# A change to a kernel

A Trainium2 kernel in raw Bass. Each change is traced through the code before it is run; then its result is given, and at the end why.

## The inputs

From the reference program:

~~~python
D_MODEL = 1024
BATCH = 1
SEQ = 256
DEPTH = 1
DEC_BATCH = 8
DEC_SEQ = 8
PAST_LEN = 2048
PAGE_SIZE = 128
HGRN_HEADS = 4
HGRN_DK = 128
HGRN_DV = 128
GLA_HEADS = 4
GLA_DK = 64
GLA_DV = 128
GLA_GATE_RANK = 16
GLA_GATE_NORMALIZER = 16.0
CHUNK = 16
N_EXPERTS = 32
TOP_K = 4
D_FF = D_MODEL
SWIGLU_LIMIT = 7.0
SWIGLU_ALPHA = 1.702
EPS = 1e-6
HK = HGRN_HEADS * HGRN_DK
HV = HGRN_HEADS * HGRN_DV
GK = GLA_HEADS * GLA_DK
GV = GLA_HEADS * GLA_DV
SPLITS = (HK, HK, HV, HV, GK, GK, GV, GLA_GATE_RANK, GV, D_MODEL, D_MODEL)
P_TOTAL = HK + HK + HV + HV + GK + GK + GV + GLA_GATE_RANK + GV + D_MODEL + D_MODEL
kernel_name = "hgrn2_gla_gated_merge_moe_adaln_step"
_drawn_inputs = setup_inputs
def setup_inputs(seed: int = 0) -> dict:
    key = jax.random.key(seed)
    ks = jax.random.split(key, 32)
    def nrm(k, shape, s):
        return jax.random.normal(k, shape, jnp.float32) * s
    D = D_MODEL
    return {
        "x_prompt": nrm(ks[0], (BATCH, SEQ, D), 1.0),
        "x_sample": nrm(ks[1], (DEC_BATCH, DEC_SEQ, D), 1.0),
        "c_prompt": nrm(ks[2], (BATCH, D), 1.0),
        "c_sample": nrm(ks[3], (DEC_BATCH, D), 1.0),
        "state_hgrn": nrm(ks[4], (DEPTH, DEC_BATCH, HGRN_HEADS, HGRN_DK, HGRN_DV), 0.1),
        "state_gla": nrm(ks[5], (DEPTH, DEC_BATCH, GLA_HEADS, GLA_DK, GLA_DV), 0.1),
        "ada_w": nrm(ks[6], (DEPTH, D, 6 * D), 0.5 * D ** -0.5),
        "ada_b": nrm(ks[7], (DEPTH, 6 * D), 0.01),
        "norm1_g": 1.0 + nrm(ks[8], (DEPTH, D), 0.02),
        "norm2_g": 1.0 + nrm(ks[9], (DEPTH, D), 0.02),
        "w_in": nrm(ks[10], (DEPTH, D, P_TOTAL), D ** -0.5),
        "hgrn_lb": 1.0 + nrm(ks[11], (DEPTH + 1, HK), 0.1),
        "hgrn_norm_g": 1.0 + nrm(ks[12], (DEPTH, HGRN_DV), 0.02),
        "gla_gate_w2": nrm(ks[13], (DEPTH, GLA_GATE_RANK, GK), GLA_GATE_RANK ** -0.5),
        "gla_gate_b": nrm(ks[14], (DEPTH, GK), 0.01),
        "gla_norm_g": 1.0 + nrm(ks[15], (DEPTH, GLA_DV), 0.02),
        "w_branch_h": nrm(ks[16], (DEPTH, HV, D), HV ** -0.5),
        "w_branch_g": nrm(ks[17], (DEPTH, GV, D), GV ** -0.5),
        "w_out": nrm(ks[18], (DEPTH, D, D), D ** -0.5),
        "router_w": nrm(ks[19], (DEPTH, D, N_EXPERTS), D ** -0.5),
        "router_b": nrm(ks[20], (DEPTH, N_EXPERTS), 0.01),
        "exp_w_gu": nrm(ks[21], (DEPTH, N_EXPERTS, D, 2 * D_FF), D ** -0.5),
        "exp_b_gu": nrm(ks[22], (DEPTH, N_EXPERTS, 2 * D_FF), 0.01),
        "exp_w_dn": nrm(ks[23], (DEPTH, N_EXPERTS, D_FF, D), D_FF ** -0.5),
        "exp_b_dn": nrm(ks[24], (DEPTH, N_EXPERTS, D), 0.01),
        "final_g": 1.0 + nrm(ks[25], (D,), 0.02),
    }
def setup_inputs(seed=0):
    import zlib
    import numpy as np
    out = dict(_drawn_inputs(seed))
    spreads = {}
    factors = {'norm2_g': 3.266,
     'hgrn_norm_g': 8.0,
     'gla_gate_b': 8.0,
     'gla_norm_g': 8.0,
     'router_b': 5.639,
     'exp_b_gu': 8.0,
     'exp_b_dn': 61.337,
     'final_g': 7.611}
    for name, (base, spread) in spreads.items():
        noise = np.random.default_rng([zlib.crc32(name.encode()), seed]).standard_normal(out[name].shape)
        drawn = base * np.exp(spread * noise) if base else spread * noise
        out[name] = __import__('jax').numpy.asarray(drawn.astype(out[name].dtype))
    for name, factor in factors.items():
        out[name] = (out[name] * factor).astype(out[name].dtype)
    return out
~~~

## The kernel

This version passes the check below. Parts that the changes do not touch are left out, as marked.

~~~python
from contextlib import ExitStack
import numpy as np
import concourse.bass as bass
from concourse import mybir
F32 = mybir.dt.float32
BF16 = mybir.dt.bfloat16
I32 = mybir.dt.int32
ACT = mybir.ActivationFunctionType
ALU = mybir.AluOpType
AX = mybir.AxisListType.X
ds = bass.ds
P = 128
D = 1024
DC = D // P
TP, NSEQ, TSQ = 256, 8, 8
T = TP + NSEQ * TSQ
TILES = [(0, 128), (128, 128), (256, 64)]
NROW = 1 + NSEQ
H = 4
RANK = 16
E = 32
TOPK = 4
CAP = 32
CH = 32
NCH = TP // CH
MAXEXTRA = TOPK * T // CAP
NI = E + MAXEXTRA + 1
NTHR = -(-T // CAP)
EPS = 1e-6
ROOT_SCALE = 1.0 / 32.0
LIMIT, ALPHA = 7.0, 1.702
GATE_NORM = 16.0
CLAMP = 40.0
NSLOT, SLOT = 12, 2048
NAHEAD = 8
GRP = P // CAP
HALF = D // GRP
LATE0 = 4808
ARENA = 21200
QT = T // 4
REC_BANKS = (0, 1, 2, 3, 4)
CONST_COLS = {}
def _constants():
    cols = []
    def put(name, a):
        b = np.zeros((P, a.shape[1]), np.float32)
        b[:a.shape[0]] = a
        CONST_COLS[name] = (sum(c.shape[1] for c in cols), a.shape[1])
        cols.append(b)
    i = np.arange(P)
    put("ident", np.eye(P))
    put("before", (i[:, None] < i[None, :]).astype(np.float32))
    put("mask_prompt", ((i[:, None] <= i[None, :]) & (i[:, None] // CH == i[None, :] // CH)).astype(np.float32))
    j = np.arange(NSEQ * TSQ)
    put("mask_sample", ((j[:, None] <= j[None, :]) & (j[:, None] // TSQ == j[None, :] // TSQ)).astype(np.float32))
    t = np.arange(T)
    first = np.where(t < TP, t % CH == 0, t % TSQ == 0)
    put("carry", np.tile(np.where(first, 0.0, 1.0), (P, 1)))
    put("seq", (j[:, None] // TSQ % 4 == np.arange(4)[None, :]).astype(np.float32))
    put("chunk", (i[:, None] // CH % 2 == np.arange(2)[None, :]).astype(np.float32))
    put("slot_no", np.tile(np.arange(P) % CAP, (P, 1)))
    put("item_no", np.tile(np.arange(NI), (P, 1)))
    e = np.arange(E)
    put("thr", np.tile(np.concatenate([[-1.0], CAP * np.arange(1, NTHR)]), (P, 1)))
# ... lines 65 to 67 left out
    put("rank_at", np.tile(rank_at, (E, 1)))
# ... lines 69 to 72 left out
    put("head_col", np.tile((np.arange(96 + P) == 96).astype(np.float32), (P, 1)))
    return np.concatenate(cols, 1)
CONSTS = _constants()
NCONST = CONSTS.shape[1]
VEC = {"ada_b": (0, 48), "norm1": (48, 8), "norm2": (56, 8), "final": (64, 8), "lb": (72, 8),
       "hgain": (80, 1), "ggain": (81, 1), "gla_b": (82, 2)}
NVEC = 84
GROUPS = [
# ... lines 81 to 88 left out
FILL = {(0, "a"): ["gq0"], (0, "b"): ["gq1"], (0, "c0"): ["gk0"],
# ... lines 90 to 94 left out
TOK = [f"tok{p}{q}" for q in range(2) for p in range(3)]
def _turns():
    def owned(names):
        return [(n, "s" if n[:2] in ("hi", "gv", "hf", "ma", "mb", "to", "ss") or n in ("logits", "lsh") or n[:-1] == "ada" else "v") for n in names]
    def blocks(g):
        return [b[0] for b in GROUPS[g][2]]
    first = ["ss1", "ada0", "adaT0"] + blocks(0) + ["ada1"] + blocks(1) + ["adaT1", "ada2", "adaT2"]
    out = [(n, o, (6 - (len(first) - 1 - i)) % 7) for i, (n, o) in enumerate(owned(first))]
    out += [(n, o, 5 + i % 2) for i, (n, o) in enumerate(owned(sum((FILL[k] for k in FILL if k[0] < 4), [])))]
    out += [(n, o, bank) for (n, o), bank in zip(owned(blocks(4)[:6]), (5, 6, 0, 1, 2, 3))]
# ... lines 105 to 115 left out
TURNS = _turns()
TURN = {name: n for n, (name, _, _) in enumerate(TURNS)}
def taken_count(n):
    return sum(1 for _, o, _ in TURNS[:n + 1] if o == TURNS[n][1])
def slot_plan():
    plan, used = [], 0
    last = [g[2][-1][0] for g in GROUPS]
# ... lines 123 to 133 left out
NPRE = len(PLAN)
GROUP_SLOT = [8, 20, 32, 36, 40, 44]
IT_SLOTS = 12
NLEAD = 3
SLOT0 = NPRE % NSLOT
def build(nc, a):
    ctx = ExitStack()
    with ctx:
        def sb(name, shape, dt=F32):
            return ctx.enter_context(nc.sbuf_tensor(name, shape, dt))
        def sem(name):
            return ctx.enter_context(nc.semaphore(name))
# ... lines 146 to 153 left out
        ones = sb("ones", [P, P])
        itemtab = sb("itemtab", [1, 2 * E + 1], I32)
        lbt = sb("lbt", [P, 3, H])
        big = arena[:, 0:6 * H * T]
        spot = [6 * H * T]
        def early(n):
            spot[0] += n
            assert spot[0] <= ARENA
            return arena[:, spot[0] - n:spot[0]]
# ... lines 163 to 176 left out
        def late(s):
            return arena[:, LATE0 + s * SLOT:LATE0 + (s + 1) * SLOT]
# ... lines 179 to 186 left out
        def cut(at, n):
            return bigv[:, at:at + n]
        HT = H * T
        def units(ap, n):
            return ap.rearrange("p (u t) -> p u t", u=n)
# ... lines 192 to 202 left out
        def C(name, rows=P):
            at, n = CONST_COLS[name]
            return consts[0:rows, at:at + n]
        def V(name):
            at, n = VEC[name]
            return vec[:, at:at + n]
        off = [0]
        def take(n):
            off[0] += n
            assert off[0] <= LATE0
            return arena[:, off[0] - n:off[0]]
        Sel = take(3 * CAP).rearrange("p (a j) -> p a j", a=3)
        SelW = take(3 * P).rearrange("p (a j) -> p a j", a=3)
        SelWT = take(T)
        gtok, h2g = take(HALF), take(HALF)
        gbuf, ubuf, sbuf_, actb = (take(HALF) for _ in range(4))
        OHI, ohi_from = take(NI), take(NI)
        assert off[0] <= 2 * HT
        off[0] = 2 * HT
        bgu = take(1024).bitcast(BF16)
        bdn = take(HALF)
        actT, dng = take(HALF), take(HALF)
        posI = take(3 * NI).rearrange("p (a i) -> p a i", a=3)
        wI = take(3 * NI).rearrange("p (a i) -> p a i", a=3)
        bsel = take(CAP // 2).bitcast(BF16)
        yacc = gates
# ... lines 229 to 231 left out
        def rtake(n, k=3):
            roff[0] += n * k
            assert roff[0] <= 6 * T
            return rt[:, roff[0] - n * k:roff[0]].rearrange("p (a e) -> p a e", a=k)
# ... lines 236 to 248 left out
        startrep = rtake(P, 1)
        frow = rtake(NI, 1)
        lower = ctx.enter_context(nc.psum_tensor("bank0", [P, 4, 512], F32))
        upper = ctx.enter_context(nc.psum_tensor("bank4", [P, 4, 512], F32))
        banks = [lower[:, g, :] for g in range(4)] + [upper[:, g, :] for g in range(4)]
# ... lines 254 to 289 left out
        selw_ready, selw_flipped, selw_copied = sem("selw_ready"), sem("selw_flipped"), sem("selw_copied")
        act_flipped, act_copied, dn_ready, dn_copied = sem("act_flipped"), sem("act_copied"), sem("dn_ready"), sem("dn_copied")
        scattered, summed = sem("scattered"), sem("summed")
        x3sq_ready, ss3_ready, scale3_ready, root3_ready, y_ready = (sem("x3sq_ready"), sem("ss3_ready"), sem("scale3_ready"),
# ... lines 294 to 297 left out
            def __init__(self, eng, sem_):
                self.eng, self.sem, self.n, self.base = eng, sem_, 0, 0
            def then_wait(self, ins):
                ins.then_inc(self.sem, 1)
                self.n += 1
                self.eng.wait_ge(self.sem, self.base + self.n)
        def wait_taken(eng, n):
            owner = TURNS[n][1]
            eng.wait_ge(taken[owner], taken_count(n))
        def bank_of(name):
            return banks[TURNS[TURN[name]][2]]
        def wait_filled(eng, name):
            eng.wait_ge(turn_filled, TURN[name] + 1)
        def landed(eng, n):
            eng.wait_ge(slot_landed[n % NSLOT], 16 * (n // NSLOT + 1))
        def item_slot(s):
            return (SLOT0 + s) % NSLOT
        def item_landed_count(s):
            return 16 * ((NPRE + s) // NSLOT + 1)
        def item_buffer(s, odd):
            return late(s) if odd and s < NAHEAD else ring[:, item_slot(s), :]
        def pair(n):
            return ring[:, n % NSLOT, :].rearrange("p (k c) -> p k c", k=2)
        HEADS = [(0, u, 0, u, 0, 128) for u in range(4)] + [(1, u, hh, 4 + 2 * u + hh, 64 * hh, 64)
                                                             for u in range(2) for hh in range(2)]
        UNITS = [(b, u) for b in range(2) for u in range(br[b]["n"])]
        FIRSTHEAD = [0, 1, 2, 3, 4, 6]
        def chunk_state(c):
            at = (c // 4 * 2 + c % 2) * P
            return banks[3 + c % 4 // 2][:, at:at + P]
        SCATTER = [4, 5, 6, 7, 0, 1, 2, 3]
        FEATURES = [2 * (n % GRP) + n // GRP for n in range(DC)]
        @block.sync
        def _(sp):
            n = 0
            def wait_slot(m):
                if m >= NSLOT:
                    kind, val = PLAN[m - NSLOT]
                    sp.wait_ge(slot_used if kind == "used" else turn_filled, val)
            def stream(src, dst):
                nonlocal n
                wait_slot(n)
                sp.dma_start(dst, src).then_inc(slot_landed[n % NSLOT], 16)
                n += 1
            def ada(i):
                for k in range(DC):
                    stream(a["ada_w"][0, k * P:(k + 1) * P, i * SLOT:(i + 1) * SLOT], ring[:, n % NSLOT, :])
            def w_in(gi):
                c0, w, _ = GROUPS[gi]
                assert n == GROUP_SLOT[gi]
                for s in range(4):
                    stream(a["w_in"][0, 2 * s * P:(2 * s + 2) * P, c0:c0 + w].rearrange("(k p) c -> p k c", p=P),
                           pair(n)[:, :, 0:w])
# ... lines 351 to 361 left out
            def load(e, s, odd):
                if s < DC:
                    src = a["exp_w_gu"][0, ds(e, 1), s * P:(s + 1) * P, :].rearrange("a p c -> p (a c)")
                    dst = item_buffer(s, odd)
                else:
                    k = 2 * (s - DC)
                    src = a["exp_w_dn"][0, ds(e, 1), k * P:(k + 2) * P, :].rearrange("a (k p) c -> p (a k) c", p=P)
                    dst = pair(item_slot(s))
                sp.dma_start(dst, src).then_inc(late_landed[s] if odd and s < NAHEAD else slot_landed[item_slot(s)], 16)
            def wait_read(s, last):
                if s == 7:
                    sp.wait_ge(gu_ready, last + 1)
                elif s == 11:
                    sp.wait_ge(dn_ready, last + 1)
                else:
                    sp.wait_ge(slot_used, last * 10 + (USED0 + (s if s < 7 else s - 1) + 1))
            def loads(e, slots, odd, last):
                for s in slots:
                    wait_read(s, last)
                    load(e, s, odd)
            def step_on(place, odd):
                last = last_item(place - 2)
                e = expert_at(place)
                loads(e, range(0, NLEAD), odd, last)
                loads(expert_at(place - 1), range(DC, IT_SLOTS), odd, last)
                loads(e, range(NLEAD, DC), odd, last)
            def expert_at(place):
                at = slice(place + E + 1, place + E + 2) if isinstance(place, int) else ds(place + (E + 1), 1)
                return sp.value_load(itemtab[0:1, at], min_val=0, max_val=E - 1)
            def last_item(e):
                at = slice(e + 1, e + 2) if isinstance(e, int) else ds(e + 1, 1)
                return sp.value_load(itemtab[0:1, at], min_val=1, max_val=NI - 1) - 1
            for s in range(IT_SLOTS):
                wait_slot(NPRE + s)
# ... lines 396 to 406 left out
            for s in range(6, NAHEAD):
                load(1, s, True)
            with sp.Fori(1, E // 2) as pairs:
                step_on(pairs * 2, False)
                step_on(pairs * 2 + 1, True)
# ... lines 412 to 417 left out
        def _(pool):
            def load_state(ui):
                b, u = UNITS[ui]
                buf = S0[:, ui % 2, :, :]
                if b == 0:
                    src = a["state_hgrn"][0, :, u, :, :].rearrange("b k v -> k b v")
                    pool.dma_start(buf, src).then_inc(state_landed[ui % 2], 16)
                else:
                    for hh in range(2):
                        src = a["state_gla"][0, :, 2 * u + hh, :, :].rearrange("b k v -> k b v")
                        pool.dma_start(buf[64 * hh:64 * hh + 64, :, :], src).then_inc(state_landed[ui % 2], 16)
# ... lines 429 to 462 left out
            for g in range(GRP):
                pool.dma_start(bdn[CAP * g:CAP * g + E, :], a["exp_b_dn"][0, :, g * HALF:(g + 1) * HALF])\
                    .then_inc(bdn_landed, 16)
        @block.tensor
        def _(pe):
            mm = nc.tensor.matmul
            ident = C("ident")
            slot = [0]
            def open_turn(name):
                n = TURN[name]
                bank = TURNS[n][2]
                last = [m for m in range(n) if TURNS[m][2] == bank]
                if last:
                    wait_taken(pe, last[-1])
                return banks[bank]
            def ada(i, between=None):
                b = open_turn(f"ada{i}")
                for k in range(DC):
                    if k == 4 and between:
                        between()
                    landed(pe, slot[0])
                    for g in range(4):
                        last = mm(b[32 * g:32 * g + 32, :], cpad[:, k, :], ring[:, slot[0] % NSLOT, g * 512:(g + 1) * 512],
                                  start=(k == 0), stop=(k == DC - 1))
                    last.then_inc(slot_used if k < DC - 1 else turn_filled, 1)
                    slot[0] += 1
            def ada_flip(i):
                b = open_turn(f"adaT{i}")
                wait_taken(pe, TURN[f"ada{i}"])
                for j in range(4):
                    last = nc.tensor.transpose(b[:, j * P:(j + 1) * P], modsb[:, j * P:(j + 1) * P], ident)
                last.then_inc(turn_filled, 1)
            def input_squares():
                pe.wait_ge(ones_set, 1)
                pe.wait_ge(xsq_summed, 1)
                b = open_turn("ss1")
                mm(b[:, 0:T], ones[:, :], hT[:, 0, :], start=True, stop=True).then_inc(turn_filled, 1)
# ... lines 500 to 539 left out
            def group(gi):
                for name, _, _ in GROUPS[gi][2]:
                    z_block(name)
            def fill(ui, place):
                for name in FILL.get((ui, place), []):
                    z_block(name)
# ... lines 546 to 551 left out
            def wait_rec_banks(upto):
                for o in "vs":
                    last = [n for n in range(upto) if TURNS[n][1] == o and TURNS[n][2] in REC_BANKS]
                    wait_taken(pe, last[-1])
            def wait_all_turns():
                for o in "vs":
                    pe.wait_ge(taken[o], sum(1 for _, x, _ in TURNS if x == o))
            bATT, bKD, bO, bU = banks[0], banks[1], banks[2], banks[3:5]
            def recurrence(bi):
                pe.wait_ge(ops_ready, bi + 1)
                pe.wait_ge(pads_set, 1)
                for ui, (b, u) in enumerate(UNITS):
# ... lines 564 to 569 left out
                    for p, (t0, tn) in enumerate(TILES):
                        last = nc.tensor.transpose(bKD[0:tn, p * P:(p + 1) * P], o["kd"][:, u, t0:t0 + tn], ident)
                    last.then_inc(kd_flipped, 1)
                    for (_, _, hh, n, p0, dk) in heads:
# ... lines 574 to 627 left out
            def spread_norms(half):
                pe.wait_ge(norms_done, half + 1)
                for g in range(4):
                    b = open_turn(f"nrm{4 * half + g}")
                    mm(b[:, 0:T], ident[CH * g:CH * g + CH, CH * g:CH * g + 1].broadcast_to([CH, P]),
                       small[CH * g:CH * g + CH, 0:T], start=True, stop=True, tile_position=(CH * g, 0))\
                        .then_inc(turn_filled, 1)
# ... lines 635 to 651 left out
            def branch(bi, f):
                s0 = slot[0]
                b = open_turn(f"{('bh', 'bg')[bi]}{f}")
                for k in range(H):
                    ins = mm(b[:, 0:T], pair(s0 + k // 2)[:, k % 2, f * P:(f + 1) * P], gates[:, 4 * bi + k, :],
                             start=(k == 0), stop=(k == H - 1))
                    if k == H - 1:
                        ins.then_inc(turn_filled, 1)
                    elif f == DC - 1 and k == 1:
                        ins.then_inc(slot_used, 1)
                if f == DC - 1:
                    slot[0] += 2
# ... lines 664 to 676 left out
            def raw_logits(f):
                pe.wait_ge(u_scaled, f + 1)
                ins = mm(banks[7][0:E, 0:T], rw[:, f, :], hT[:, f, :], start=(f == 0), stop=(f == DC - 1))
                if f == DC - 1:
                    ins.then_inc(turn_filled, 1)
            def quarter_sums(b, src, start, stop):
                for g in range(4):
                    ins = mm(b[CH * g:CH * g + CH, 0:QT], ones[:, 0:CH], src[:, g * QT:(g + 1) * QT], start=start, stop=stop,
                             tile_position=(0, CH * g))
                return ins
# ... lines 687 to 718 left out
            for g in range(4):
                b = open_turn(f"spread{g}")
                mm(b[:, 0:QT], ident[CH * g:CH * g + CH, CH * g:CH * g + 1].broadcast_to([CH, P]), r4[CH * g:CH * g + CH, :],
                   start=True, stop=True, tile_position=(CH * g, 0)).then_inc(turn_filled, 1)
            wait_taken(pe, TURN["lsh"])
# ... lines 724 to 729 left out
            for p, (t0, tn) in enumerate(TILES):
                last = mm(b[0:tn, p * E:(p + 1) * E], logT[:, t0:t0 + tn], ident[0:E, 0:E], start=False, stop=True,
                          skip_group_check=True)
            last.then_inc(turn_filled, 1)
            for q in range(2):
                for p, (t0, tn) in enumerate(TILES):
                    b = open_turn(f"tok{p}{q}")
                    for j in range(4):
                        if p == 0:
                            pe.wait_ge(h2_ready, 4 * q + j + 1)
                            pe.wait_ge(h2_samples, 4 * q + j + 1)
                        last = nc.tensor.transpose(b[0:tn, j * P:(j + 1) * P], hT[:, 4 * q + j, t0:t0 + tn], ident)
                    last.then_inc(turn_filled, 1)
            pe.wait_ge(sel_routed, 1)
# ... lines 744 to 751 left out
            def chunk(k):
                at = (k % 2) * P + (k // 2) * CAP
                return slice(at, at + CAP)
            def part(g):
                return slice(CAP * g, CAP * g + CAP)
            def columns(g):
                return slice(HALF * g, HALF * g + HALF)
            def gather(j):
                pe.wait_ge(sel_ready, j + 1)
                for p in range(3):
                    for g in range(GRP):
                        last = mm(banks[0][part(g), 0:HALF], Sel[:, p, :], h2tok[:, p, columns(g)],
                                  start=(p == 0), stop=(p == 2), tile_position=(0, CAP * g))
                last.then_inc(gathered, 1)
            def flip_gathered(j):
                pe.wait_ge(gtok_copied, j + 1)
                for x in range(2):
                    last = nc.tensor.transpose(banks[0][:, HALF + x * P:HALF + (x + 1) * P], gtok[:, x * P:(x + 1) * P], ident)
                last.then_inc(gtok_flipped, 1)
            def scatter(i, x):
                pe.wait_ge(summed, i * 2 + (x + 1))
                for g in range(GRP):
                    last = mm(upper[:, g, 0:T], dng[part(g), x * P:(x + 1) * P], SelWT[part(g), :],
                              start=True, stop=True, tile_position=(CAP * g, 0))
                last.then_inc(scattered, 1)
            def flip_weights(j):
                pe.wait_ge(selw_ready, j + 1)
                for p, (t0, tn) in enumerate(TILES):
                    last = nc.tensor.transpose(banks[3][:, t0:t0 + tn], SelW[0:tn, p, :], ident[0:tn, 0:tn])
                last.then_inc(selw_flipped, 1)
            def wait_weights(s, pairs, odd):
                if s >= NAHEAD:
                    pe.wait_ge(slot_landed[item_slot(s)], pairs * 32 + (16 * odd + item_landed_count(s)))
                elif odd:
                    pe.wait_ge(late_landed[s], pairs * 16 + 16)
                else:
                    pe.wait_ge(slot_landed[item_slot(s)], pairs * 16 + item_landed_count(s))
            def item(i, pairs, odd):
                pe.wait_ge(h2g_copied, i + 1)
                pe.wait_ge(bsel_ready, i + 1)
                out = banks[1][:, :].rearrange("p (m c) -> p m c", m=2)
                bias = bgu.rearrange("p (m c) -> p m c", m=2)
                for g in range(GRP):
                    mm(out[part(g), :, :], bsel[0:96, :], bias[0:96, :, columns(g)], start=True, stop=False,
                       tile_position=(0, CAP * g))
                for k in range(DC):
                    wait_weights(k, pairs, odd)
                    w = item_buffer(k, odd).rearrange("p (m c) -> p m c", m=2)
                    for g in range(GRP):
                        last = mm(out[part(g), :, :], h2g[:, chunk(k)], w[:, :, columns(g)], start=False, stop=(k == DC - 1),
                                  tile_position=(0, CAP * g))
                    last.then_inc(gu_ready if k == DC - 1 else slot_used, 1)
                gather(i + 1)
                pe.wait_ge(dn_copied, i + 1)
                pe.wait_ge(selw_copied, i + 1)
                scatter(i, 0)
                pe.wait_ge(act_ready, i + 1)
                for x in range(2):
                    last = nc.tensor.transpose(banks[2][:, x * P:(x + 1) * P], actb[:, x * P:(x + 1) * P], ident)
                last.then_inc(act_flipped, 1)
                flip_gathered(i + 1)
                pe.wait_ge(act_copied, i + 1)
                for k in range(DC):
                    if k % 2 == 0:
                        wait_weights(DC + k // 2, pairs, odd)
                    for g in range(GRP):
                        last = mm(banks[2][part(g), HALF:2 * HALF], actT[:, chunk(k)],
                                  pair(item_slot(DC + k // 2))[:, k % 2, columns(g)],
                                  start=(k == 0), stop=(k == DC - 1), tile_position=(0, CAP * g))
                    if k % 2:
                        last.then_inc(dn_ready if k == DC - 1 else slot_used, 1)
                    if k == 3:
                        scatter(i, 1)
                flip_weights(i + 1)
            X = NI
            b = open_turn("count")
            for s in range(3):
                mm(b[0:E, 0:2], sel[:, s, :], ones[:, 0:2], start=(s == 0), stop=False)
            mm(b[0:E, 1:2], C("tie", 1), ones[0:1, 0:1], start=False, stop=False)
            for s in range(3):
                mm(b[0:E, 2:2 + E], ones[:, 0:E], sel[:, s, :], start=False, stop=False)
            mm(b[0:E, 2:2 + E], ones[0:1, 0:E], C("tie", 1), start=False, stop=True).then_inc(turn_filled, 1)
            pe.wait_ge(keys_compared, 1)
            b = open_turn("order")
            mm(b[0:E, 0:1], smaller[0:E, 0, :], ones[0:E, 0:1], start=True, stop=True)
            for g in range(3):
                last = mm(b[0:E, 1 + g * E:1 + (g + 1) * E], ones[0:E, 0:E], smaller[0:E, 0, :], start=True, stop=True)
            last.then_inc(turn_filled, 1)
            wait_taken(pe, TURN["tok21"])
            gather(0)
            pe.wait_ge(nitems_ready, 1)
            pe.wait_ge(places_ready, 1)
            b = open_turn("place")
            mm(b[0:E, 0:1], places_upto[0:E, 0, 0:E], nitems[0:E, 0, :], start=True, stop=True)
            mm(b[0:E, 1:2], places_upto[0:E, 0, 1:E + 1], nitems[0:E, 0, :], start=True, stop=True)
            mm(b[0:1, 2:3 + E], nitems[0:E, 0, :], places_upto[0:E, 0, :], start=True, stop=True)
            mm(b[0:1, 3 + E:3 + 2 * E], C("e_col", E), at_place[0:E, 0, :], start=True, stop=True).then_inc(turn_filled, 1)
            flip_gathered(0)
            wait_taken(pe, TURN["place"])
            _, first = nc.values_load_multi_w_load_instructions(itemtab[0:1, 0:5], engines=[mybir.EngineType.PE],
                                                                min_val=0, max_val=NI - 1)
            pe.wait_ge(comb_ready, 1)
            b = open_turn("posT")
            for p, (t0, tn) in enumerate(TILES):
                last = nc.tensor.transpose(b[0:E, t0:t0 + tn], posm[0:tn, p, :], ident[0:tn, 0:tn])
            last.then_inc(turn_filled, 1)
            flip_weights(0)
            pe.wait_ge(ohi_ready, 1)
            b = open_turn("xitems")
            mm(b[0:96, X:2 * X], place_of[0:E, 0, :], ohi_from[0:E, :], start=True, stop=True)
            mm(b[:, 0:X], startrep[0:E, 0, :], ohi_from[0:E, :], start=True, stop=True).then_inc(turn_filled, 1)
            wait_taken(pe, TURN["xitems"])
            b = open_turn("xpos")
            for p, (t0, tn) in enumerate(TILES):
                last = mm(b[0:tn, p * X:(p + 1) * X], posT[:, t0:t0 + tn], OHI[0:E, :], start=True, stop=True)
            last.then_inc(turn_filled, 1)
            pe.wait_ge(selw_copied, 1)
            b = open_turn("xcomb")
            for p, (t0, tn) in enumerate(TILES):
                last = mm(b[0:tn, p * X:(p + 1) * X], SelWT[0:E, t0:t0 + tn], OHI[0:E, :], start=True, stop=True)
            last.then_inc(turn_filled, 1)
            wait_all_turns()
            def first_item(e):
                at = slice(e, e + 1) if isinstance(e, int) else ds(e, 1)
                return pe.value_load(itemtab[0:1, at], min_val=0, max_val=NI - 1)
            for x in range(4):
                with pe.Fori(first[x], first[x + 1]) as i:
                    item(i, x // 2, x % 2)
            with pe.Fori(1, E // 4) as fours:
                _, n = nc.values_load_multi_w_load_instructions(itemtab[0:1, ds(fours * 4, 5)], engines=[mybir.EngineType.PE],
                                                                min_val=0, max_val=NI - 1)
                for x in range(4):
                    with pe.Fori(n[x], n[x + 1]) as i:
                        item(i, fours * 2 + x // 2, x % 2)
            count = first_item(E)
            pe.wait_ge(dn_copied, count + 1)
            pe.wait_ge(selw_copied, count + 1)
            pe.wait_ge(h2g_copied, count + 1)
            scatter(count, 0)
            for g in range(GRP):
                last = mm(banks[g][:, 0:T], dng[part(g), P:2 * P], SelWT[part(g), :], start=True, stop=True,
                          tile_position=(CAP * g, 0))
            last.then_inc(scattered, 1)
            for n in range(8):
                pe.wait_ge(x3sq_ready, n + 1)
                last = quarter_sums(banks[SCATTER[0]], hT[:, FEATURES[n], :], n == 0, n == 7)
            last.then_inc(ss3_ready, 1)
            pe.wait_ge(r4_ready, 2)
            for g in range(4):
                last = mm(lower[:, g, 0:QT], ident[CH * g:CH * g + CH, CH * g:CH * g + 1].broadcast_to([CH, P]),
                          r4[CH * g:CH * g + CH, :], start=True, stop=True, tile_position=(CH * g, 0))
            last.then_inc(scale3_ready, 1)
        @block.scalar
        def _(act):
            S = Steps(act, scalar_step)
            A = nc.scalar.activation
            act.dma_start(cT, a["cT"]).then_inc(c_landed, 16)
            act.dma_start(xT[:, :, :], a["xT"]).then_inc(x_landed, 16)
            act.dma_start(consts[:, :], a["consts"]).then_inc(consts_landed, 16)
            act.dma_start(vec[:, :], a["vec"]).then_inc(consts_landed, 16)
            act.wait_ge(c_landed, 16)
            A(csig, cT, ACT.Sigmoid).then_inc(csig_ready, 1)
            act.wait_ge(x_landed, 16)
            A(hT[:, :, :], xT[:, :, :], ACT.Square, scale=ROOT_SCALE).then_inc(xsq_ready, 1)
            def copy_mod(i):
                wait_filled(act, f"ada{i}")
                if i:
                    wait_taken(act, TURN[f"adaT{i - 1}"])
                A(modsb, bank_of(f"ada{i}")[:, :], ACT.Copy).then_inc(taken["s"], 1)
            act.wait_ge(lbexp_wanted, 1)
            A(lbt[:, 0:2, :], lbt[:, 0:2, :], ACT.Exp).then_inc(lbexp_ready, 1)
            wait_filled(act, "ss1")
            A(small[:, 0:T], bank_of("ss1")[:, 0:T], ACT.Sqrt, bias=C("eps")).then_inc(taken["s"], 1)
            copy_mod(0)
            scratch, sig_names = [0], []
            def sig_scratch(name):
                m = scratch[0]
                wait_filled(act, name)
                if m >= 2:
                    wait_taken(act, TURN[sig_names[m - 2]])
                else:
                    act.wait_ge(h_ready, 4)
                sig_names.append(name)
                A(small[:, (m % 2) * T:(m % 2 + 1) * T], bank_of(name)[:, 0:T], ACT.Sigmoid).then_inc(sig_ready, 1)
                scratch[0] += 1
# ... lines 937 to 941 left out
            def branch_exps(bi):
                o = br[bi]
                w0 = 3 * bi
                if bi == 0:
                    act.wait_ge(exp_wanted, 1)
                    A(o["D"], o["D"], ACT.Ln).then_inc(exp_ready, 1)
                for j, (dst, sign) in enumerate((("D", 1.0), ("qs", 1.0), ("D", -1.0), ("D", 1.0))):
                    src = "D" if j < 3 else "B"
                    act.wait_ge(exp_wanted, w0 + (2, 3, 3, 4)[j])
                    if j == 2:
                        act.wait_ge(exp_ready, 6 + 1 if bi else 3)
                    A(o[dst], o[src], ACT.Exp, scale=sign).then_inc(exp_ready, 1)
            branch_exps(0)
            copy_mod(1)
            def copy_v(name, at):
                p = int(name[2])
                wait_filled(act, name)
                if p < 2:
                    ins = A(vtok[:, p, at:at + 512], bank_of(name)[:, :], ACT.Copy)
                else:
                    for h in range(2):
                        ins = A(vtok[0:64, p, at + h * 256:at + (h + 1) * 256], bank_of(name)[64 * h:64 * h + 64, 0:256], ACT.Copy)
                ins.then_inc(taken["s"], 1)
            for p in range(3):
# ... lines 966 to 969 left out
            def empty(name):
                if name[:2] == "gv":
                    copy_v(name, 512)
                elif name[:2] == "gg":
                    sig_scratch(name)
                elif name[:2] == "mb":
                    wait_filled(act, name)
                    A(mb[:, int(name[2]), :], bank_of(name)[:, 0:T], ACT.Sigmoid).then_inc(taken["s"], 1)
                elif name == "low1":
                    act.wait_ge(low_wanted, 1)
                    S.then_wait(A(br[1]["D"], br[1]["D"], ACT.Exp))
                    A(br[1]["D"], br[1]["D"], ACT.Ln, bias=1.0).then_inc(low_ready, 1)
            def fill(ui, *places):
                for place in places:
                    for name in FILL.get((ui, place), []):
                        empty(name)
            def recurrence(bi):
                for ui, (b, u) in enumerate(UNITS):
# ... lines 988 to 991 left out
                    if ui:
                        act.wait_ge(su_ready, heads[0][3])
                    A(kdtok[:, 0:2, :].rearrange("p a b -> p (a b)"), banks[1][:, 0:2 * P], ACT.Copy)
                    A(kdtok[0:64, 2, :], banks[1][0:64, 2 * P:3 * P], ACT.Copy).then_inc(kd_copied, 1)
                    fill(ui, "a", "u", "b")
                    for h in heads:
# ... lines 998 to 1003 left out
            def sigmoid_ma(f):
                wait_filled(act, f"ma{f}")
                A(ma[:, f, :], bank_of(f"ma{f}")[:, 0:T], ACT.Sigmoid).then_inc(taken["s"], 1)
# ... lines 1007 to 1012 left out
                sigmoid_ma(f)
            recurrence(1)
            empty("mb6")
            empty("mb7")
            act.wait_ge(root_wanted, 2)
            A(small[:, 0:T], small[:, 0:T], ACT.Sqrt).then_inc(root_ready, 1)
            for f in range(DC):
                act.wait_ge(x_updated, f + 1)
                if f >= 3:
                    act.wait_ge(x2sq_added, f - 2)
                A(sq[f % 2 + 1 if f else 0], xT[:, f, :], ACT.Square, scale=ROOT_SCALE).then_inc(x2sq_ready, 1)
                if f == 4:
                    wait_filled(act, "lsh")
                    A(lsh, bank_of("lsh")[0:NROW, 0:E], ACT.Copy).then_inc(taken["s"], 1)
            wait_filled(act, "logits")
            A(logT, bank_of("logits")[0:E, 0:T], ACT.Copy).then_inc(taken["s"], 1)
            wait_filled(act, "ss2")
            A(r4, bank_of("ss2")[:, 0:QT], ACT.Sqrt, bias=C("eps")).then_inc(taken["s"], 1)
            for f in range(DC):
                act.wait_ge(h2_scaled, f // 2 + 1)
                A(hT[:, f, 0:TP], hT[:, f, 0:TP], ACT.Identity, bias=modT[:, 24 + f, 0:1]).then_inc(h2_ready, 1)
            act.wait_ge(rexp_wanted, 1)
            A(comb, comb, ACT.Exp).then_inc(rexp_ready, 1)
            for q in range(2):
                for p, (t0, tn) in enumerate(TILES):
                    wait_filled(act, f"tok{p}{q}")
                    A(h2tok[0:tn, p, q * 512:(q + 1) * 512], bank_of(f"tok{p}{q}")[0:tn, :], ACT.Copy).then_inc(taken["s"], 1)
            def copy_gathered(j):
                act.wait_ge(gathered, j + 1)
                A(gtok, banks[0][:, 0:HALF], ACT.Copy).then_inc(gtok_copied, 1)
            def copy_flipped(j):
                act.wait_ge(gtok_flipped, j + 1)
                A(h2g, banks[0][:, HALF:2 * HALF], ACT.Copy).then_inc(h2g_copied, 1)
            def copy_weights(flips):
                act.wait_ge(selw_flipped, flips)
                A(SelWT, banks[3][:, 0:T], ACT.Copy).then_inc(selw_copied, 1)
            def item(i):
                act.wait_ge(gate_clamped, i + 1)
                A(sbuf_, gbuf, ACT.Sigmoid, scale=ALPHA).then_inc(swish_ready, 1)
                copy_gathered(i + 1)
                act.wait_ge(act_flipped, i + 1)
                A(actT, banks[2][:, 0:HALF], ACT.Copy).then_inc(act_copied, 1)
                copy_flipped(i + 1)
                act.wait_ge(dn_ready, i + 1)
                A(dng, banks[2][:, HALF:2 * HALF], ACT.Copy).then_inc(dn_copied, 1)
                copy_weights(i + 2)
            copy_gathered(0)
            copy_flipped(0)
            copy_weights(1)
            act.wait_ge(bdn_landed, 16 * GRP)
            A(dng, bdn, ACT.Copy).then_inc(dn_copied, 1)
            wait_taken(act, TURN["place"])
            count = act.value_load(itemtab[0:1, E:E + 1], min_val=E, max_val=NI - 1)
            with act.Fori(0, count) as i:
                item(i)
            for n in range(8):
                act.wait_ge(x3_updated, n + 1)
                A(hT[:, FEATURES[n], :], xT[:, FEATURES[n], :], ACT.Square, scale=ROOT_SCALE).then_inc(x3sq_ready, 1)
            act.wait_ge(ss3_ready, 1)
            A(r4, banks[SCATTER[0]][:, 0:QT], ACT.Sqrt, bias=C("eps")).then_inc(root3_ready, 1)
        @block.vector
        def _(dve):
            S = Steps(dve, vector_step)
            step = S.then_wait
            TT, TS, STT = nc.vector.tensor_tensor, nc.vector.tensor_scalar, nc.vector.scalar_tensor_tensor
            nc.vector.memset(ones[:, :], 1.0).then_inc(ones_set, 1)
            step(nc.vector.memset(cpad, 0.0))
            nc.vector.memset(vtok[64:128, 2, :], 0.0)
            nc.vector.memset(attT[64:128, :, TP:T], 0.0).then_inc(pads_set, 1)
            dve.wait_ge(csig_ready, 1)
            TT(cpad[:, :, 0:NROW], cT, csig, ALU.mult).then_inc(cond_ready, 1)
            dve.wait_ge(xsq_ready, 1)
            step(TT(hT[:, 0:4, :], hT[:, 0:4, :], hT[:, 4:8, :], ALU.add))
            step(TT(hT[:, 0:2, :], hT[:, 0:2, :], hT[:, 2:4, :], ALU.add))
            TT(hT[:, 0, :], hT[:, 0, :], hT[:, 1, :], ALU.add).then_inc(xsq_summed, 1)
            dve.wait_ge(consts_landed, 32)
            lb2 = V("lb").rearrange("p (l h) -> p l h", l=2)
            step(TT(lbt[:, 2, :], lb2[:, 0, :], lb2[:, 1, :], ALU.max))
            TT(lbt[:, 0:2, :], lb2, lbt[:, 2:3, :].broadcast_to([P, 2, H]), ALU.subtract).then_inc(lbexp_wanted, 1)
            dve.wait_ge(lbexp_ready, 1)
            step(TT(lbt[:, 2, :], lbt[:, 0, :], lbt[:, 1, :], ALU.add))
            step(nc.vector.reciprocal(lbt[:, 2, :], lbt[:, 2, :]))
            step(TT(lbt[:, 0, :], lbt[:, 0, :], lbt[:, 2, :], ALU.mult))
            step(TS(lbt[:, 1, :], lbt[:, 0, :], -1.0, 1.0, ALU.mult, ALU.add))
            def add_mod_bias(i):
                wait_filled(dve, f"adaT{i}")
                v = bank_of(f"adaT{i}")[:, :].rearrange("p (j g r) -> p j g r", j=4, g=4)[:, :, :, 0:NROW]
                o = modT[:, 16 * i:16 * i + 16, :].rearrange("p (g j) r -> p j g r", j=4)
                bias = V("ada_b")[:, 16 * i:16 * i + 16].rearrange("p (g j) -> p j g", j=4).unsqueeze(3)\
                    .broadcast_to([P, 4, 4, NROW])
                TT(o, v, bias, ALU.add).then_inc(taken["v"], 1)
            def gain(at, name):
                return STT(modT[:, at:at + 8, :], modT[:, at:at + 8, :], 1.0,
                           V(name).unsqueeze(2).broadcast_to([P, 8, NROW]), ALU.add, ALU.mult)
# ... lines 1107 to 1119 left out
            def spread(row):
                return row.unsqueeze(1).broadcast_to([P, DC, T])
# ... lines 1122 to 1130 left out
            def gated(name, dst, factor):
                m = scratch[0]
                dve.wait_ge(sig_ready, m + 1)
                STT(dst, bank_of(name)[:, 0:T], factor, small[:, (m % 2) * T:(m % 2 + 1) * T], ALU.mult, ALU.mult)\
                    .then_inc(taken["v"], 1)
                scratch[0] += 1
# ... lines 1137 to 1148 left out
                def wait_exp():
                    got[0] += 1
                    dve.wait_ge(exp_ready, got[0])
# ... lines 1152 to 1157 left out
                def parts(ap):
                    return [ap[:, :, 0:TP].rearrange("p u (c t) -> p u c t", t=CH),
                            ap[:, :, TP:T].rearrange("p u (c t) -> p u c t", t=TSQ)]
                Bp, Dp = parts(o["B"]), parts(o["D"])
                def against(pos, flip):
                    for x, (b, d, t) in enumerate(zip(Bp, Dp, (CH, TSQ))):
                        at = (t - 1) if pos == "last" else t // 2 - 1
                        ref = b[:, :, :, at:at + 1].broadcast_to([P, n, NCH, t])
                        ins = TT(d, ref, b, ALU.subtract) if flip else TT(d, b, ref, ALU.subtract)
                    return ins
# ... lines 1168 to 1211 left out
            def fill(ui, *places):
                for place in places:
                    for name in FILL.get((ui, place), []):
                        empty(name)
            def mask_chunks(bi, n):
                if n:
                    dve.wait_ge(u_ready, n)
                wait_taken(dve, TURN["gv2" if bi else "hi2"])
                for p in range(2):
                    ins = TT(vmask[bi][p], vtok[:, p, n * P:(n + 1) * P].unsqueeze(1).broadcast_to([P, 2, P]),
                             C("chunk").unsqueeze(2).broadcast_to([P, 2, P]), ALU.mult)
                ins.then_inc(vmask_ready, 1)
            def mask_sequences(bi, n):
                if n:
                    dve.wait_ge(su_ready, n)
                wait_taken(dve, TURN["gv2" if bi else "hi2"])
                TT(vblk[:, :, :], vtok[0:64, 2, n * P:(n + 1) * P].unsqueeze(1).broadcast_to([64, 4, P]),
                   C("seq", 64).unsqueeze(2).broadcast_to([64, 4, P]), ALU.mult).then_inc(vblk_ready, 1)
# ... lines 1230 to 1274 left out
            def norm_roots(half):
                dve.wait_ge(o_summed, 4 * half + 4)
                TS(small[:, 0:T], banks[7][:, 0:T], 1.0 / P, EPS, ALU.mult, ALU.add).then_inc(root_wanted, 1)
            def norm_inverse(half):
                dve.wait_ge(root_ready, half + 1)
                nc.vector.reciprocal(small[:, 0:T], small[:, 0:T]).then_inc(norms_done, 1)
            def normalise(half):
                for n in range(4 * half, 4 * half + 4):
                    wait_filled(dve, f"nrm{n}")
                    TT(gates[:, n, :], gates[:, n, :], bank_of(f"nrm{n}")[:, 0:T], ALU.mult).then_inc(taken["v"], 1)
            def merge_first(f):
                wait_filled(dve, f"bh{f}")
                TT(merged[:, f, :], ma[:, f, :], bank_of(f"bh{f}")[:, 0:T], ALU.mult).then_inc(taken["v"], 1)
# ... lines 1288 to 1307 left out
            def split_bias(part):
                if part == 0:
                    dve.wait_ge(bgu_landed, 48)
                    step(TS(bgu[0:96, :], bguf, 1.0, None, ALU.mult))
                elif part == 1:
                    step(TT(bguf, bguf, bgu[0:96, :], ALU.subtract))
                elif part == 2:
                    TS(bgu[32:64, :], bguf[32:64, :], 1.0, None, ALU.mult)
                    step(TS(bgu[64:96, :], bguf[64:96, :], 1.0, None, ALU.mult))
                elif part == 3:
                    step(TT(bguf[64:96, :], bguf[64:96, :], bgu[64:96, :], ALU.subtract))
                    step(TS(bgu[64:96, :], bguf[64:96, :], 1.0, None, ALU.mult))
# ... lines 1320 to 1410 left out
            b = bank_of("place")
            TS(itemtab[0:1, 0:2 * E + 1], b[0:1, 2:3 + 2 * E], 1.0, None, ALU.mult)
            TS(bounds[0:E, 0, :], b[0:E, 0:2], 1.0, None, ALU.mult).then_inc(taken["v"], 1)
            dve.wait_ge(taken["v"], taken_count(TURN["place"]))
# ... lines 1415 to 1423 left out
            X = NI
# ... lines 1425 to 1440 left out
            def col(tab, p, j):
                return tab[:, p, j:j + 1] if isinstance(j, int) else tab[:, p, ds(j, 1)]
            def select(j):
                for p in range(3):
                    ins = TS(Sel[:, p, :], C("slot_no")[:, 0:CAP], col(posI, p, j), None, ALU.is_equal)
                ins.then_inc(sel_ready, 1)
            def select_bias(j):
                c = OHI[0:96, j:j + 1] if isinstance(j, int) else OHI[0:96, ds(j, 1)]
                TS(bsel[0:96, :], ones[0:96, 0:CAP], c, None, ALU.mult).then_inc(bsel_ready, 1)
            def add_scattered(i, x):
                dve.wait_ge(scattered, i * 2 + (x + 1))
                acc = yacc[:, :, :].rearrange("p (g x) t -> p g x t", x=2)[:, :, x, :]
                TT(acc, acc, upper[:, :, 0:T], ALU.add).then_inc(summed, 1)
            def item(i):
                dve.wait_ge(gathered, i + 1)
                select(i + 1)
                dve.wait_ge(gu_ready, i + 1)
                TS(gbuf, banks[1][:, 0:HALF], LIMIT, None, ALU.min).then_inc(gate_clamped, 1)
                step(TS(ubuf, banks[1][:, HALF:2 * HALF], -LIMIT, LIMIT, ALU.max, ALU.min))
                step(STT(ubuf, ubuf, 1.0, gbuf, ALU.add, ALU.mult))
                dve.wait_ge(swish_ready, i + 1)
                TT(actb, ubuf, sbuf_, ALU.mult).then_inc(act_ready, 1)
                add_scattered(i, 0)
                for p in range(3):
                    ins = TS(SelW[:, p, :], C("slot_no"), col(posI, p, i), col(wI, p, i), ALU.is_equal, ALU.mult)
                ins.then_inc(selw_ready, 1)
                select_bias(i + 1)
                add_scattered(i, 1)
            PER_ITEM = 2
            n0 = S.n
            count = dve.value_load(itemtab[0:1, E:E + 1], min_val=E, max_val=NI - 1)
            with dve.Fori(0, count) as i:
                S.base = i * PER_ITEM
                item(i)
                assert S.n == n0 + PER_ITEM
            S.base = (count - 1) * PER_ITEM
            dve.wait_ge(summed, count * 2 + 1)
            def samples(ap):
                return ap.rearrange("p c (b t) -> p c b t", t=TSQ)
# ... lines 1480 to 1501 left out
def kernel(**inputs):
    import numpy as _np
    import concourse.bacc as _bacc
    from concourse import mybir as _mybir
    from concourse.bass_utils import run_bass_kernel_spmd as _run
    def fm(v):
        return _np.asarray(v).reshape(-1, P).T
# ... lines 1509 to 1531 left out
    aps = {k: nc.dram_tensor(f"in_{k}", v.shape, _mybir.dt.from_np(v.dtype), kind="ExternalInput").ap()
           for k, v in arrays.items()}
    for k, s in outs.items():
        aps[k] = nc.dram_tensor(f"out_{k}", s, _mybir.dt.float32, kind="ExternalOutput").ap()
# ... lines 1536 to 1541 left out
~~~

## The check

Each version is built for the chip and then run in the instruction-level simulator with its race detector on. The run must end, and the outputs must be finite and agree with the reference within bounds. A version can fail by a data race, a semaphore race, a deadlock, NaN or inf, wrong values, a read of memory that it has not written, or a refusal by the build. The simulator fills memory that was never written with NaN and refuses most reads of bytes that still belong to an earlier tile.

## Change 1, to the kernel above

~~~diff
--- before.py
+++ after.py
@@ -807,11 +807,12 @@
                 scatter(i, 0)
                 pe.wait_ge(act_ready, i + 1)
                 for x in range(2):
-                    last = nc.tensor.transpose(banks[2][:, x * P:(x + 1) * P], actb[:, x * P:(x + 1) * P], ident)
-                last.then_inc(act_flipped, 1)
+                    nc.tensor.transpose(banks[2][:, x * P:(x + 1) * P], actb[:, x * P:(x + 1) * P], ident)\
+                        .then_inc(act_flipped, 1)
                 flip_gathered(i + 1)
-                pe.wait_ge(act_copied, i + 1)
                 for k in range(DC):
+                    if k < 2:
+                        pe.wait_ge(act_copied, i * 2 + (k + 1))
                     if k % 2 == 0:
                         wait_weights(DC + k // 2, pairs, odd)
                     for g in range(GRP):
@@ -848,7 +849,7 @@
             mm(b[0:1, 3 + E:3 + 2 * E], C("e_col", E), at_place[0:E, 0, :], start=True, stop=True).then_inc(turn_filled, 1)
             flip_gathered(0)
             wait_taken(pe, TURN["place"])
-            _, first = nc.values_load_multi_w_load_instructions(itemtab[0:1, 0:5], engines=[mybir.EngineType.PE],
+            _, first = nc.values_load_multi_w_load_instructions(itemtab[0:1, 0:E // 2 + 1], engines=[mybir.EngineType.PE],
                                                                 min_val=0, max_val=NI - 1)
             pe.wait_ge(comb_ready, 1)
             b = open_turn("posT")
@@ -874,15 +875,14 @@
             def first_item(e):
                 at = slice(e, e + 1) if isinstance(e, int) else ds(e, 1)
                 return pe.value_load(itemtab[0:1, at], min_val=0, max_val=NI - 1)
-            for x in range(4):
+            for x in range(E // 2):
                 with pe.Fori(first[x], first[x + 1]) as i:
                     item(i, x // 2, x % 2)
-            with pe.Fori(1, E // 4) as fours:
-                _, n = nc.values_load_multi_w_load_instructions(itemtab[0:1, ds(fours * 4, 5)], engines=[mybir.EngineType.PE],
-                                                                min_val=0, max_val=NI - 1)
-                for x in range(4):
-                    with pe.Fori(n[x], n[x + 1]) as i:
-                        item(i, fours * 2 + x // 2, x % 2)
+            _, second = nc.values_load_multi_w_load_instructions(itemtab[0:1, E // 2:E + 1], engines=[mybir.EngineType.PE],
+                                                                 min_val=0, max_val=NI - 1)
+            for x in range(E // 2):
+                with pe.Fori(second[x], second[x + 1]) as i:
+                    item(i, E // 4 + x // 2, x % 2)
             count = first_item(E)
             pe.wait_ge(dn_copied, count + 1)
             pe.wait_ge(selw_copied, count + 1)
@@ -1050,8 +1050,9 @@
                 act.wait_ge(gate_clamped, i + 1)
                 A(sbuf_, gbuf, ACT.Sigmoid, scale=ALPHA).then_inc(swish_ready, 1)
                 copy_gathered(i + 1)
-                act.wait_ge(act_flipped, i + 1)
-                A(actT, banks[2][:, 0:HALF], ACT.Copy).then_inc(act_copied, 1)
+                for x in range(2):
+                    act.wait_ge(act_flipped, i * 2 + (x + 1))
+                    A(actT[:, x * P:(x + 1) * P], banks[2][:, x * P:(x + 1) * P], ACT.Copy).then_inc(act_copied, 1)
                 copy_flipped(i + 1)
                 act.wait_ge(dn_ready, i + 1)
                 A(dng, banks[2][:, HALF:2 * HALF], ACT.Copy).then_inc(dn_copied, 1)
~~~

### Trace

**Step 1. The hunks in order.**
- Hunk 1 (PE `item`): each of the two transposes into `banks[2][:, x*P:(x+1)*P]` increments `act_flipped`. The single `act_copied` wait becomes `i*2+(k+1)` at k = 0 and k = 1 of the down loop, which reads `actT[:, chunk(k)]` and writes `banks[2][part(g), HALF:2*HALF]`.
- Hunk 2 (PE): `first` loads `itemtab[0:1, 0:17]` instead of `0:5`.
- Hunk 3 (PE): the four static loops and the `fours` loop become 16 static `Fori` loops over `first`, a load `second` of `itemtab[0:1, 16:33]`, and 16 loops with `pairs = 8 + x//2`.
- Hunk 4 (ACT `item`): the copy from `banks[2][:, 0:HALF]` into `actT` is split in two, each waiting for `act_flipped >= i*2+(x+1)` and incrementing `act_copied`.

Constants: GRP = 128/32 = 4, HALF = 256, E = 32. Bank 2 holds 512 fp32: transposes in columns 0–255, down output in 256–511.

**Step 2. Do the semaphore counts still meet?** Both semaphores now gain 2 per item.
- i = 0: ACT waits for `act_flipped` 1, 2; PE waits for `act_copied` 1, 2.
- i = 20: 41 and 42 on both.
- i = count−1: 2·count−1 and 2·count.

Each semaphore has one incrementing engine. The Trainium skill, "PSUM — Partial Sum Buffer", states that ScalarE's queue is strict FIFO and that matmuls start and complete in program order, so each value names one instruction. No other printed line waits on either semaphore. Every wait is reachable: the transposes need only `act_ready`, the copies need only the transposes. No cycle and no ambiguous wait arise.

**Step 3. Does each down matmul read a finished half of `actT`?** `chunk(k)` starts at `(k%2)*128 + (k//2)*32`.
- k = 0: 0–31, half 0, after `act_copied >= 2i+1`.
- k = 1: 128–159, half 1, after `2i+2`.
- k = 2: 32–63; k = 7: 224–255, both behind the two waits.

The SBUF reads are covered. In the other direction, copy x of item i+1 overwrites `actT` only after transpose x of item i+1 completes, which follows the down matmuls of item i in matmul order. `actT` is safe both ways.

**Step 4. Is ACT's first copy ordered against PE's second transpose?** Item i = 0 on PE:
- transpose 0 writes `banks[2][:, 0:128]`, `act_flipped` becomes 1;
- transpose 1 writes `banks[2][:, 128:256]` next, with no wait before it.

On ACT, `act.wait_ge(act_flipped, i * 2 + (x + 1))` with x = 0 passes at 1, and the copy reads `banks[2][:, 0:128]` on all 128 partitions. Nothing makes that read wait for transpose 1, and nothing makes transpose 1 wait for the read: PE's first wait on `act_copied` comes later, at k = 0. The earlier ACT wait `gathered >= i+2` in `copy_gathered(i + 1)` is met by matmuls issued before the transposes, so it gives no order either. In the old code the one increment sat on the last transpose, which closed this pair.

The columns are disjoint, but the bank and all four quadrants are shared. The Trainium skill, "PSUM — Partial Sum Buffer", reports that a TensorE write and a ScalarE read on one bank × quadrant collide even at disjoint columns, and that PSUM has to be guarded by bank × quadrant rather than by address. The pair is an unordered bank conflict, present from the first item.

**Step 5. Is ACT's second copy ordered against the k = 0 matmuls?** PE passes `pe.wait_ge(act_copied, i * 2 + (k + 1))` at k = 0 once copy 0 has completed. It then issues four matmuls into `banks[2][part(g), 256:512]`, g = 0..3, one per quadrant. ACT's copy 1 follows copy 0 directly, its wait (`act_flipped >= 2i+2`) needing only transpose 1, and reads `banks[2][:, 128:256]`. PE waits for copy 1 only at k = 1. `wait_weights(DC, pairs, odd)` at k = 0 waits on a DMA semaphore and `flip_gathered` on `gtok_copied`, an earlier ACT instruction; neither covers copy 1. This is a second PE-write/ACT-read pair on bank 2, and the timing favours real overlap, since both start as copy 0 ends. The `start=True` at k = 0 clears written-bits, not data, so the values that copy 1 reads are not erased by it; the fault is the conflict itself.

**Step 6. The other users of bank 2.** `A(dng, banks[2][:, HALF:2 * HALF], ...)` waits for `dn_ready >= i+1`, on the last down matmul. The transposes of item i+1 come after `pe.wait_ge(dn_copied, i + 1)` of that item, value i+2, which is the initial `bdn` copy plus items 0..i. That order is unchanged and holds.

**Step 7. Does the unrolled expert loop visit the same items with the same `pairs`?** Old: place = 4·fours + x, `pairs = 2·fours + x//2` = place//2, `odd` = place%2. New:
- x = 0 of `first`: place 0, pairs 0; x = 15: place 15, pairs 7, odd 1, bound `first[16]` = `itemtab[16]`.
- x = 0 of `second`: place 16, pairs 8; x = 15: place 31, pairs 15, odd 1, bound `second[16]` = `itemtab[32]`.

These match place//2, so `wait_weights` sees the same values, now as Python integers. Both slices hold 17 entries inside `itemtab`'s 65. The writer is `TS(itemtab[0:1, 0:2 * E + 1], ...)`, ahead of the instruction that increments `taken["v"]`, and both loads follow `wait_taken(pe, TURN["place"])`. The removed `fours` loop carried only a value load and no wait. The iteration is equivalent.

**Step 8. Can the build hold the larger loads?** `first` keeps 17 values live from hunk 2's place through the first 16 loops, against 5 before, beside each loop's counter and the wait expressions; `second` needs another 17, after `first` is dead if the allocator frees it. The item body is emitted 32 times on PE instead of 8. How many registers the PE sequencer offers and how many values one such load accepts, the Trainium skill does not say. A refusal is possible, and the printed lines neither show nor exclude it. Operands in the split copy and transposes are fp32, PSUM to SBUF on ACT, element-aligned at byte offsets 0 and 512, and legal.

**Step 9. Weighing.** Counts, `actT` coverage and the expert indexing close. Two pairs on bank 2 stay open in every item on every schedule: copy 0 against transpose 1 (step 4), met first at i = 0, and copy 1 against the k = 0 matmuls (step 5). A register refusal would come earlier, at build, but it is only possible and rests on nothing printed. A detector tracking bytes alone would miss both pairs, since the columns are disjoint; the check names bank conflicts as races. The forecast is a data race in the form of a PSUM bank conflict on bank 2.

Verdict before the run: it fails with a data race (chance of passing: 10 in 100).

### Result

The version failed with a data race.

~~~text
PsumBankConflict: PSUM bank conflict (core 0): Activation READ(bank0) and the earlier PE WRITE(bank0) both use PSUM bank 2, partitions 0-31, and nothing orders them: the earlier instruction is PE instruction #1012 and engine Activation is only synchronized with PE instructions through #1011.
Prior Instruction I-2102 :  PE Matmult out=[dt.float32@bank0_set+1152:[[2048, 128], [1, 128]]] in=[dt.float32@consts_set:[[1341, 128], [1, 128]], dt.float32@arena_set+2208:[[21200, 128], [1, 128]]] start_tensor_calc=True stop_tensor_calc=True is_transpose=True tile_size=(128, 128) tile_position=(0, 0)  update:S[act_flipped]++1
Current Instruction I-6878 : ACT Activation wait:S[act_flipped]>=R[Activation_tmp_6875] out=[dt.float32@arena_set+3840:[[21200, 128], [1, 128]]] in=[dt.float32@bank0_set+1024:[[2048, 128], [1, 128]], 0, 1, 0] func=ActivationFunctionType.Copy  update:S[act_copied]++1
~~~

## Trying a fix

Step 4 found it: #1012 writes bank0_set+1152 (transpose 1), I-6878 reads bank0_set+1024 (copy 0), and Activation is synchronized only through #1011. Moving half 1 to bank 3 closes this pair and step 5's and keeps the split; an extra wait would remove the overlap.

~~~diff
--- before.py
+++ after.py
@@ -808,5 +808,5 @@
                 pe.wait_ge(act_ready, i + 1)
                 for x in range(2):
-                    nc.tensor.transpose(banks[2][:, x * P:(x + 1) * P], actb[:, x * P:(x + 1) * P], ident)\
+                    nc.tensor.transpose(banks[2 + x][:, x * P:(x + 1) * P], actb[:, x * P:(x + 1) * P], ident)\
                         .then_inc(act_flipped, 1)
                 flip_gathered(i + 1)
@@ -1053,5 +1053,5 @@
                 for x in range(2):
                     act.wait_ge(act_flipped, i * 2 + (x + 1))
-                    A(actT[:, x * P:(x + 1) * P], banks[2][:, x * P:(x + 1) * P], ACT.Copy).then_inc(act_copied, 1)
+                    A(actT[:, x * P:(x + 1) * P], banks[2 + x][:, x * P:(x + 1) * P], ACT.Copy).then_inc(act_copied, 1)
                 copy_flipped(i + 1)
                 act.wait_ge(dn_ready, i + 1)
~~~

Copy 0 then reads bank 2 while transpose 1 writes bank 3, and copy 1 reads bank 3 while k = 0 writes bank 2. Bank 3 is free: `selw_copied >= i+1` precedes the transposes, and `act_copied >= 2i+2` at k = 1 precedes `flip_weights(i + 1)`. Counts are unchanged. The remaining risk is a fault in the unrolled loops that the conflict hid, such as a bad load or register use; passing is likely. Chance of passing: 88 in 100.

The patched version passed the check.

The run confirms that the split transposes and copies and the unrolled expert loops pass the check once half 1 sits in bank 3; the patched version was not run on a chip. The patch cures the fault: it adds no wait and gives up no part of the change, but lets bank 3 serve two uses per item. Waiting for both transposes before copy 0, and for both copies at k = 0, would also mend it, at the price of the overlap.

## Why change 1 failed

TensorE and ScalarE may not use one PSUM bank and quadrant at once, and disjoint columns still collide, as the Trainium skill, "PSUM — Partial Sum Buffer", reports. Before the change, one increment on the last transpose and one whole copy kept the two engines apart. A chip is harmed when the two accesses overlap: the skill reports `PSUM_COLLISION` and mostly wrong read data.

The trace in hindsight. Step 4 decided it: it named the pair that the run reported and applied the bank × quadrant rule. Step 2 says too much where it writes that the transposes need only `act_ready` and the copies only the transposes: PE also waits for `dn_copied`, `selw_copied` and `summed` before the transposes, and ACT waits for `gate_clamped` and `gathered` before the copies. Those waits stood there before the change, so its finding of no cycle stands. Step 6 holds: the `dn_copied` value i+2 counts the initial `bdn` copy plus items 0..i, as the wait of item i+1 needs. Step 9 says that the check names bank conflicts as races; the printed check lists data races without naming bank conflicts, and only the result shows that it counts them so. Step 8's doubt is settled: the build accepted both 17-value loads. So is step 9's about a byte-only detector: the one used tracks banks. Step 5's second pair is not in the message and was not run separately; the patched version removes it by reading half 1 from bank 3.

To carry over. When a PSUM copy on ScalarE or VectorE may start after the first of several TensorE writes, list every TensorE write to that bank and quadrant that comes after the awaited write and before TensorE waits for the copy. Disjoint columns do not separate them; a different bank, a different quadrant or a wait does.
